# Hybrid SSD and S5 block with gating, norms and output projection

A Trainium2 kernel in Tile, and a series of changes to it. Each change is traced through the code, then its result is given.

The kernel normalises 1088 tokens (1024 prompt, 64 sample), projects them, runs an S5 path and an eight-group SSD path, and ends with gated down-projections, an output projection and a final norm. `dense` builds each 128-channel tile from token blocks (3 by default) of 24 matmuls (hi/lo splits of both operands) in a `d` PSUM bank, and an `evac` closure empties it. `drive` interleaves a side generator such as `ssd` with these blocks by a credit count, and `flush` drains what is left. All matmuls pass through one `Ordered` wrapper, which keeps their issue order equal to code order. Data dependencies and slot releases between engines are tracked per tile, with a fixed number of slots per tag.

## The inputs

The reference program's inputs, by name, type and shape:

~~~text
x_prompt: float32 [1, 1024, 1024]
x_sample: float32 [8, 8, 1024]
state_conv: float32 [1, 8, 3, 4096]
state_ssm: float32 [1, 8, 32, 64, 128]
state_s5_re: float32 [1, 8, 64, 64]
state_s5_im: float32 [1, 8, 64, 64]
norm_w: float32 [1, 1024]
w_in: float32 [1, 1024, 10272]
conv_w: float32 [1, 4, 4096]
conv_b: float32 [1, 4096]
dt_bias: float32 [1, 32]
A_log: float32 [1, 32]
D_ssd: float32 [1, 32]
ssd_norm_w: float32 [1, 2048]
w_down_ssd: float32 [1, 2048, 1024]
lam_re: float32 [1, 64, 64]
lam_im: float32 [1, 64, 64]
log_dt: float32 [1, 64]
B_re: float32 [1, 64, 64, 16]
B_im: float32 [1, 64, 64, 16]
C_re: float32 [1, 64, 16, 64]
C_im: float32 [1, 64, 16, 64]
D_s5: float32 [1, 1024]
w_glu: float32 [1, 1024, 1024]
b_glu: float32 [1, 1024]
w_down_s5: float32 [1, 1024, 1024]
w_out: float32 [1, 1024, 1024]
final_norm_w: float32 [1024]
~~~

## The kernel

This version passes the check below. Parts that the changes do not touch are left out, as marked.

~~~python
import math
from contextlib import ExitStack
from itertools import chain
import numpy as np
import concourse.bacc as bacc
import concourse.bass as bass
import concourse.tile as tile
from concourse import mybir
from concourse.bass_utils import run_bass_kernel_spmd
F32 = mybir.dt.float32
F32R = mybir.dt.float32r
I32 = mybir.dt.int32
AF = mybir.ActivationFunctionType
ALU = mybir.AluOpType
MUL, ADD, SUB, MAX, MIN = ALU.mult, ALU.add, ALU.subtract, ALU.max, ALU.min
P = 128
TOK = 1088
BLOCKS = ((0, 512), (512, 288), (800, 288))
HALF, QTR = 544, 272
RAW, SQ = 4, 5
RATE_S5, RATE_SSD = 1.7, 1.65
WARM = 8
EPS = 1e-6
NOSYNC = mybir.DependencyInfo(mybir.DependencyClass.NoSync, mybir.DependencyReason.DATA)
NEG = -1e30
W_GLU, W_DS5, W_DSSD, W_OUT = 80, 88, 96, 112
C_ID, C_TRI, C_NEG, C_STRI, C_SNEG, C_SBLK, C_SB8, C_EYE, C_ONE, C_R4, C_S3 = 0, 128, 256, 384, 448, 512, 576, 584, 600, 728, 732
NCONST = 736
K_NW, K_CW, K_CB, K_SNW, K_BG, K_DS, K_D5, K_DTB, K_AL, K_FW = 0, 8, 136, 168, 184, 192, 208, 216, 248, 280
NPACK = 288
class Ordered:
    def __init__(self, tc, engine):
        self.tc, self.engine, self.last, self.filler = tc, engine, None, None
    def __getattr__(self, name):
        f = getattr(self.engine, name)
        def call(*args, **kw):
            ins = f(*args, **kw).ins
            if self.last is not None:
                self.tc.add_manual_dep(ins, self.last.name, NOSYNC, reason="order")
            self.last = ins
            if self.filler:
                filler, self.filler = self.filler, None
                next(filler, None)
                self.filler = filler
        return call
class Kernel:
    def __init__(self, ctx, tc, a):
        self.ctx, self.tc, self.a, self.nc = ctx, tc, a, tc.nc
        self.n = 0
        self.pe = Ordered(tc, tc.nc.tensor)
        self.sync0 = Ordered(tc, tc.nc.sync)
        self.side = []
        self.credit = 0.0
        self.sums = None
    def pool(self, name, side=None, **kw):
        p = self.tc.tile_pool(name=name, bufs=1, side=side, reuse_waits="tile", **kw)
        return p
    def name(self, s):
        self.n += 1
        return f"{s}_{self.n}"
    def t(self, pool, shape, tag, bufs=1, dt=F32):
        return pool.tile(shape, dt, tag=tag, bufs=bufs, name=self.name(tag))
    def mm(self, *args, **kw):
        self.pe.matmul(*args, **kw)
    def tr(self, *args):
        self.pe.transpose(*args)
    def psum(self, tag):
        bufs = {"d": 3, "t": 2, "y": 2, "s": 1}[tag]
        return self.pp.tile([P, 512], F32, tag=tag, bufs=bufs, name=self.name("ps" + tag))
    def rsqrt_steps(self, pool, v, shape, tag, V):
        y = self.t(pool, shape, tag + "y")
        w = self.t(pool, shape, tag + "w")
        V.tensor_scalar(y.bitcast(I32), v.bitcast(I32), 1, None, op0=ALU.logical_shift_right)
        yield y
        V.tensor_scalar(y.bitcast(I32), y.bitcast(I32), -1, 0x5F3759DF, op0=MUL, op1=ADD)
        yield y
        V.tensor_scalar(v, v, -0.5, None, op0=MUL)
        yield y
        for _ in range(3):
            V.tensor_tensor(w, v, y, op=MUL)
            yield y
            V.tensor_tensor(w, w, y, op=MUL)
            yield y
            V.scalar_tensor_tensor(y, w, 1.5, y, op0=ADD, op1=MUL)
            yield y
    def rsqrt(self, pool, v, shape, tag, V=None):
        for y in self.rsqrt_steps(pool, v, shape, tag, V or self.nc.vector):
            pass
        return y
    def weights(self, idx, sync=None, S=None, V=None, width=P):
        nc = self.nc
        raw = self.t(self.wp, [P, 8, width], "raw", 2)
        hi = self.t(self.wp, [P, 8, width], "whi", 2, F32R)
        lo = self.t(self.wp, [P, 8, width], "wlo", 2, F32R)
        (sync or nc.sync).dma_start(raw, self.a["wt"][idx] if idx is not None else self.a["wdt"])
        if S is None:
            self.split((hi, lo, raw), nc.scalar, nc.vector)
        return hi, lo, raw
    @staticmethod
    def split(w, S, V):
        hi, lo, raw = w
        S.copy(hi, raw)
        V.tensor_tensor(lo, raw, hi.bitcast(F32), op=SUB)
    def dense(self, idx, xh, xl, evac, width=P, blocks=BLOCKS, w=None):
        wh, wl, _ = w or self.weights(idx, width=width)
        n = 8
        for bi, (b0, nb) in enumerate(blocks):
            ps = self.psum("d")
            for k in range(n):
                for j, (l, m) in enumerate(((wh, xh), (wl, xh), (wh, xl))):
                    self.mm(ps[:width, :nb], l[:, k % 8], m[k][:, b0:b0 + nb],
                            start=k == 0 and j == 0, stop=k == n - 1 and j == 2)
            evac(bi, b0, nb, ps[:width, :nb])
            yield nb * len(blocks) / TOK if len(blocks) > 1 else 1
    def drive(self, main, rate=0.0):
        for part in main:
            self.credit += rate * (part or 1)
            while self.credit >= 1:
                self.credit -= 1
                self.stage()
    def stage(self):
        while self.side:
            try:
                next(self.side[0])
                return True
            except StopIteration:
                self.side.pop(0)
        return False
    def flush(self):
        while self.stage():
            pass
        self.credit = 0.0
    def cmul_steps(self, E, tmp, shape, ore, oim, ar, ai, br, bi, tag="cm"):
        for o, x, y, op in ((ore, br, bi, SUB), (oim, bi, br, ADD)):
            t1 = self.t(tmp, shape, tag + "1")
            t2 = self.t(tmp, shape, tag + "2")
            E.tensor_tensor(t1, ar, x, op=MUL)
            yield
            E.tensor_tensor(t2, ai, y, op=MUL)
            yield
            E.tensor_tensor(o, t1, t2, op=op)
            yield
    def cmul(self, *args, **kw):
        for _ in self.cmul_steps(*args, **kw):
            pass
    def setup(self):
# ... lines 147 to 151 left out
        self.dp = ctx.enter_context(self.tc.tile_pool(name="dram", bufs=1, space=bass.MemoryType.DRAM))
# ... lines 153 to 160 left out
        for nm, sh in (("cs", [32, TOK]), ("yz", [16, P, TOK]), ("ssq", [8, TOK]), ("rs", [8, TOK]),
                       ("sz5", [8, P, TOK]), ("ta", [8, P, TOK]), ("tb", [8, P, TOK]), ("mb", [8, P, TOK])):
            self.d[nm] = [self.dp.tile(sh[1:], F32, tag=f"{nm}{i}", name=f"d_{nm}{i}") for i in range(sh[0])] \
                if len(sh) == 3 else self.dp.tile(sh, F32, tag=nm, name=f"d_{nm}")
    def zt(self):
        return self.t(self.sg, [P, 512], "zt", 3)
    def norm_in(self, tiles, dst, V, params):
        nc, a, pk = self.nc, self.a, self.pk
        S, G = Ordered(self.tc, nc.scalar), Ordered(self.tc, nc.gpsimd)
# ... lines 170 to 173 left out
        W = HALF // 4
# ... lines 175 to 177 left out
        def weight(j, cuts=(0, 8)):
            ws[j] = [self.t(self.wp, [P, 8, P], tag, 2, dt) for tag, dt in (("whi", F32R), ("wlo", F32R), ("raw", F32))]
            for k in zip(cuts, cuts[1:]):
                sync.dma_start(ws[j][2][:, slice(*k)], a["wt"][tiles[j]][:, slice(*k)])
                yield
        def weight_split(j, k0, k1):
            wh, wl, wr = (x[:, k0:k1] for x in ws[j])
            S.copy(wh, wr)
            V.tensor_tensor(wl, wr, wh.bitcast(F32), op=SUB)
        def product(j, h, k):
            wh, wl, _ = ws[j]
            for b in range(2):
                if k == 0:
                    bank[j, h, b] = self.psum("tdyddtyd"[4 * h + 2 * (j % 2) + b])
                for i, (l, m) in enumerate(((wh, self.hh), (wl, self.hh), (wh, self.hl))):
                    self.mm(bank[j, h, b][:, :QTR], l[:, k], m[k][:, part(h, b)], start=k + i == 0, stop=k == 7 and i == 2)
        def pair(j, h, lag):
            for k in range(8 + lag):
# ... lines 196 to 208 left out
                yield
        def some(g, n):
            for _ in range(n):
                next(g, None)
        with ExitStack() as st:
# ... lines 214 to 223 left out
            def load(h, k):
                xr[h, k] = self.t(p0, [P, HALF], "x", 16)
                sync.dma_start(xr[h, k], a["xt"][:, k, sl(h)])
            def split_hi(k, h):
                S.activation(self.hh[k][:, sl(h)], xr[h, k], AF.Copy, scale=nw(k))
            def split_lo(k, h):
                V.scalar_tensor_tensor(self.hl[k][:, sl(h)], xr[h, k], nw(k), self.hh[k][:, sl(h)].bitcast(F32), op0=MUL, op1=SUB)
            def square(k, h, E):
                t = sq[h, k] = self.t(p0, [P, HALF], "sq", SQ)
                if E is S:
                    S.activation(t, xr[h, k], AF.Square)
                else:
                    E.tensor_tensor(t, xr[h, k], xr[h, k], op=MUL)
            def add(k, h):
                if k == 0 and h:
                    acc[h] = self.psum("s")
                for j in range(4):
                    self.mm(acc[h][32 * j:32 * j + 32, :W], on, sq[h, k][:, W * j:W * j + W], start=k == 0, stop=k == 7)
            def norms(h):
                v = self.t(p0, [P, W], "v")
                V.tensor_scalar(v, acc[h][:, :W], 1.0 / 1024, EPS, op0=MUL, op1=ADD)
                rs = self.rsqrt(p0, v, [P, W], "r", V)
                half[h] = self.t(p0, [P, 4, W], "sq", SQ)
                V.tensor_tensor(half[h], rs.unsqueeze(1).to_broadcast([P, 4, W]),
                                self.cn[:, C_R4:C_R4 + 4].unsqueeze(2).to_broadcast([P, 4, W]), op=MUL)
            def spread(h, b):
                ps = self.psum("s")
                self.mm(ps[:, :QTR], self.ones, half[h][:, 2 * b:2 * b + 2].rearrange("p j w -> p (j w)"), start=True, stop=True)
                S.copy(rsb[:, part(h, b)], ps[:, :QTR])
            def gates(h, js):
                todo = []
                for j in js:
                    for b in range(2):
                        z, th = raw[j, h, b], self.zt()[:, :QTR]
                        G.tensor_tensor(z, z, rsb[:, part(h, b)], op=MUL)
                        S.activation(th, z, AF.Tanh, scale=0.5)
                        todo.append((z, th, dst[j][:, part(h, b)]))
                        if len(todo) > 1:
                            gate(*todo.pop(0))
                        yield
                gate(*todo.pop())
            def gate(z, th, out):
                V.scalar_tensor_tensor(z, th, 1.0, z, op0=ADD, op1=MUL)
                sync.dma_start(out, z)
            def finish(h):
                def scale(k):
                    (G if h and k % 2 else V).tensor_tensor(xr[h, k], xr[h, k], rsb[:, sl(h)], op=MUL)
                scale(0)
                scale(1)
                for k in range(8):
                    if k < 6:
                        scale(k + 2)
                    split_hi(k, h)
                    split_lo(k, h)
                    yield
# ... lines 279 to 308 left out
            A = pair(0, 0, 2)
# ... lines 310 to 319 left out
            A = pair(0, 1, 2)
# ... lines 321 to 336 left out
            A = pair(2, 0, 4)
            some(A, 1)
            gt = gates(0, (0, 1))
            for k in range(1, 12):
                some(A, 1)
                some(gt, 1)
                if k in (7, 8):
                    spread(1, k - 7)
            some(A, 9)
            fA = finish(0)
            gt = chain(gates(1, (0, 1)), gates(0, (2, 3)), gates(1, (2, 3)))
            A = pair(2, 1, 4)
            some(weight(4), 1)
            some(weight(5), 1)
            for k in range(12):
                some(A, 1)
                some(fA, 1)
                some(gt, k < 5)
                if k == 8:
                    weight_split(4, 0, 2)
                    weight_split(4, 2, 8)
            some(A, 9)
            weight_split(5, 0, 2)
            weight_split(5, 2, 8)
            for _ in finish(1):
                pass
            some(gt, 99)
        V.filler = None
        yield
        for h in range(2):
            yield from pair(4, h, 4)
    def decays(self, p):
        nc, pk, cn = self.nc, self.pk, self.cn
        V, S = nc.vector, nc.scalar
        W = 288
# ... lines 372 to 374 left out
        if True:
# ... lines 376 to 434 left out
            tots = self.psum("y")
            self.mm(tots[:64, :32], cn[:64, C_SBLK:C_SBLK + 64], da[:64, 256:], start=True, stop=True)
            V.tensor_tensor(self.dec[:64, 256:], tots[:64, :32], self.ncs[:64, 256:], op=ADD)
            S.activation(self.dec[:, :256], self.dec[:, :256], AF.Exp)
            S.activation(self.dec[:64, 256:], self.dec[:64, 256:], AF.Exp)
            ts = self.psum("s")
            self.mm(ts[:, :256], self.ones[:64], dab.rearrange("p b h -> p (b h)"), start=True, stop=True)
            S.activation(self.etots, ts[:, :256], AF.Exp)
            yield
    def conv_tile(self, p, idx, mt, out):
        nc = self.nc
        V, S, G = nc.vector, nc.scalar, nc.gpsimd
        xp = self.t(p, [P, 1115], "xp", 2)
        sv = xp[:, 1027:].rearrange("p (b t) -> p b t", t=11)
        G.tensor_copy(xp[:, 0:3], self.cso[:, mt, 0])
        G.tensor_copy(sv[:, :, 0:3], self.cso[:, mt, 1:9])
        def evac(bi, b0, nb, ps):
            if bi < 2:
                S.copy(xp[:, 3 + b0:3 + b0 + nb], ps)
            else:
                S.copy(xp[:, 3 + b0:1027], ps[:, :224])
                S.copy(sv[:, :, 3:11], ps[:, 224:].rearrange("p (b t) -> p b t", t=8))
                G.tensor_copy(self.cso[:, mt, 0], xp[:, 1024:1027])
                G.tensor_copy(self.cso[:, mt, 1:9], sv[:, :, 8:11])
                xc = self.t(p, [P, 1115], "xc", 8)
                cw = lambda j: self.cwh[:, mt * 4 + j:mt * 4 + j + 1]
                W = 1112
                S.activation(xc[:, :W], xp[:, 3:], AF.Identity, bias=self.cwh[:, 128 + mt:129 + mt], scale=cw(3))
                for j in (2, 1, 0):
                    V.scalar_tensor_tensor(xc[:, :W], xp[:, j:j + W], cw(j), xc[:, :W], op0=MUL, op1=ADD)
                S.activation(xp[:, :W], xc[:, :W], AF.Tanh)
                V.scalar_tensor_tensor(xc[:, :W], xp[:, :W], 1.0, xc[:, :W], op0=ADD, op1=MUL)
                out.append(xc)
        yield from self.dense(idx, self.hh, self.hl, evac)
    def gate_tile(self, p, idx, out):
        nc = self.nc
        sz = self.t(p, [P, TOK], "sz", 3)
        out.append(sz)
        def evac(bi, b0, nb, ps):
            th = self.zt()
            nc.scalar.activation(th[:, :nb], ps, AF.Tanh, scale=0.5)
            nc.vector.scalar_tensor_tensor(sz[:, b0:b0 + nb], th[:, :nb], 1.0, ps, op0=ADD, op1=MUL)
        yield from self.dense(idx, self.hh, self.hl, evac)
    def silu_evac(self, dst, b0, ps, sync=None):
        nc, nb = self.nc, ps.shape[1]
        th = self.zt()
        nc.scalar.activation(th[:, :nb], ps, AF.Tanh, scale=0.5)
        nc.vector.scalar_tensor_tensor(th[:, :nb], th[:, :nb], 1.0, ps, op0=ADD, op1=MUL)
        (sync or nc.sync).dma_start(dst[:, b0:b0 + nb], th[:, :nb])
    def silu_out(self, idx, dst):
        yield from self.dense(idx, self.hh, self.hl, lambda bi, b0, nb, ps: self.silu_evac(dst, b0, ps))
    def tanh_out(self, idx, dst):
        nc = self.nc
        def evac(bi, b0, nb, ps):
            th = self.zt()
            nc.scalar.activation(th[:, :nb], ps, AF.Tanh, scale=0.5)
            nc.sync.dma_start(dst[:, b0:b0 + nb], th[:, :nb])
        yield from self.dense(idx, self.hh, self.hl, evac)
    def ssd(self, p, g, xcs, szs):
        nc, a = self.nc, self.a
        V, S, G = nc.vector, nc.scalar, nc.gpsimd
# ... lines 496 to 502 left out
        def prepare(c):
            smp = c == 8
            L = 64 if smp else P
            hc = c * 32 + 4 * g
            cl = slice(c * P, c * P + L)
            ea = self.t(p, [P, 4, L], "bca", 2)
            nc.sync.dma_start(ea, self.d["cs"][4 * g:4 * g + 4, cl].partition_broadcast(P))
            if smp:
                xs = []
                for src in (x0, x1, Bc, Cc):
                    d = self.t(p, [P, 64], "xsm", 4)
                    G.tensor_copy(d.rearrange("p (b t) -> p b t", t=8),
                                  src[:, 1027:].rearrange("p (b t) -> p b t", t=11)[:, :, :8])
                    xs.append(d)
            else:
                xs = [s[:, cl] for s in (x0, x1, Bc, Cc)]
            pt = self.psum("t")
            for j in range(3):
                self.tr(pt[:L, j * P:(j + 1) * P], xs[j], self.ident)
            self.mm(pt[:L, 384:384 + L], xs[2], xs[3], start=True, stop=True)
            m = self.t(p, [P, 4, L], "msk", 2)
            ng = self.cn[:64, C_SNEG:C_SNEG + 64] if smp else self.neg
            V.tensor_tensor(m[:L], ea[:L], ng.unsqueeze(1).to_broadcast([L, 4, L]), op=ADD)
            for h in range(4):
                S.activation(m[:L, h], m[:L, h], AF.Exp, bias=self.ncs[:L, hc + h:hc + h + 1])
            bt = None if smp else self.t(p, [P, P], "bt", 2)
            if not smp:
                S.copy(bt, pt[:, 256:384])
            xdt = self.t(p, [P, 256], "xdt", 2)
            V.tensor_tensor(h4(xdt[:L]), h4(pt[:L, :256]), self.dt[:L, hc:hc + 4].unsqueeze(2).to_broadcast([L, 4, 64]), op=MUL)
            xd = self.t(p, [P, 256], "xd", 2)
            G.tensor_tensor(h4(xd[:L]), h4(xdt[:L]), self.dec[:L, hc:hc + 4].unsqueeze(2).to_broadcast([L, 4, 64]), op=MUL)
            V.tensor_tensor(m[:L], m[:L], pt[:L, 384:384 + L].unsqueeze(1).to_broadcast([L, 4, L]), op=MUL)
            if c > 0:
                S.activation(ea, ea, AF.Exp)
                G.tensor_tensor(ea, ea, xs[3].unsqueeze(1).to_broadcast([P, 4, L]), op=MUL)
            bx = smp and [stack(h, pt[:, 256:384], xd) for h in range(2)]
            chunk[c] = (L, hc, cl, xs, ea, m, bt, xdt, xd, bx)
        def stack(h, bs, xd):
            own, other, last = (slice(32 * q, 32 * q + 32) for q in (h, 1 - h, 2))
            b3, x3 = self.t(p, [96, P], "b3", 2, F32R), self.t(p, [96, 256], "x3", 2, F32R)
            S.copy(b3[own], bs[own])
            S.copy(b3[last], bs[own])
            V.tensor_tensor(b3[other], bs[own], b3[own].bitcast(F32), op=SUB)
            S.copy(x3[own], xd[own])
            S.copy(x3[other], xd[own])
            V.tensor_tensor(x3[last], xd[own], x3[own].bitcast(F32), op=SUB)
            bx = self.t(p, [96, 4, P], "bx", 2, F32R)
            V.tensor_tensor(bx, b3.bitcast(F32).unsqueeze(1).to_broadcast([96, 4, P]),
                            self.cn[:96, C_S3:C_S3 + 4].unsqueeze(2).to_broadcast([96, 4, P]), op=MUL)
            return bx, x3
        def outputs(c):
            L, hc, cl, xs, ea, m, bt, xdt, xd, bx = chunk[c]
            smp = c == 8
            if not smp:
                sp = self.psum("s")
                self.mm(sp[:, :256], bt, xd, start=True, stop=True)
                new = self.t(p, [P, 256], "st", 2)
                if c == 0:
                    V.tensor_copy(new, sp[:, :256])
                else:
                    V.tensor_tensor(h4(new), h4(state[0]), self.etot[:, hc:hc + 4].unsqueeze(2).to_broadcast([P, 4, 64]), op=MUL)
                    V.tensor_tensor(new, new, sp[:, :256], op=ADD)
            for q in range(2):
                yp = self.psum("y")
                two = [(2 * q + hh, yp[64 * hh:64 * hh + 64, :L]) for hh in range(2)]
                hs = lambda h: slice(64 * h, 64 * h + 64)
                for h, o in two:
                    self.mm(o, xdt[:L, hs(h)], m[:L, h], start=True, stop=c == 0)
                if smp:
                    for b in range(8):
                        for h, o in two:
                            self.mm(o[:, 8 * b:8 * b + 8], s0[:, b, hs(h)], ea[:, h, 8 * b:8 * b + 8], start=False, stop=b == 7)
                elif c > 0:
                    for h, o in two:
                        self.mm(o, state[0][:, hs(h)], ea[:, h], start=False, stop=True)
                V.scalar_tensor_tensor(ys[q][:, cl], xs[q], self.pk[:, K_DS + 2 * g + q:K_DS + 2 * g + q + 1], yp[:, :L], op0=MUL, op1=ADD)
            if not smp:
                state[0] = new
                if c == 7:
                    nc.sync.dma_start(a["ssm_p"][g], new)
                return
            et = self.etots.rearrange("p (b h) -> p b h", h=32)[:, :, 4 * g:4 * g + 4]
            s4 = s0.rearrange("p b (h q) -> p b h q", h=4)
            G.tensor_tensor(s4, s4, et.unsqueeze(3).to_broadcast([P, 8, 4, 64]), op=MUL)
        def round_(r):
            bx, x3 = chunk[8][-1][r]
            for tag, b in (("s", 0), ("t", 2)):
                sp = self.psum(tag)
                for j in range(2):
                    self.mm(sp[:, 256 * j:256 * j + 256], bx[:, b + j], x3, start=True, stop=True)
                sv = s0[:, 4 * r + b:4 * r + b + 2].rearrange("p b q -> p (b q)")
                V.tensor_tensor(sv, sv, sp, op=ADD)
        prepare(0)
        yield
        for c in range(9):
            if c < 8:
                prepare(c + 1)
                yield
            if c == 0 and self.sums:
                self.sums()
                yield
            outputs(c)
            yield
        for q in range(2):
            V.scalar_tensor_tensor(ys[q], ys[q], 0.5, szs[q], op0=MUL, op1=MUL)
            nc.sync.dma_start(self.d["yz"][2 * g + q], ys[q])
            S.activation(xcs[q][:, :TOK], ys[q], AF.Square)
        for r in range(2):
            round_(r)
            yield
        nc.sync.dma_start(a["ssm_s"][g], s0)
        def sums():
            ps = self.psum("s")
            for j in range(4):
                for q in range(2):
                    self.mm(ps[32 * j:32 * j + 32, :272], self.ones[:, :32], xcs[q][:, 272 * j:272 * j + 272], start=q == 0, stop=q == 1)
            r = self.zt()[:, :272]
            S.copy(r, ps[:, :272])
            for j in range(4):
                nc.sync.dma_start(self.d["ssq"][g:g + 1, 272 * j:272 * j + 272], r[32 * j:32 * j + 1])
        self.sums = sums
    def s5_params(self, p, px, V):
        nc, a = self.nc, self.a
        G = nc.gpsimd
        prm = self.t(p, [P, 3, 32], "prm")
        self.sync0.dma_start(prm, a["s5p"])
        bp = self.t(px, [P, 2, 32, 16], "bp")
# ... lines 631 to 687 left out
        def reduce(x):
            n = tm("rn", 32)
            V.tensor_scalar(n, x, 1.0 / two_pi, 12582912.0, op0=MUL, op1=ADD)
            yield
            V.tensor_scalar(n, n, 12582912.0, None, op0=SUB)
            yield
            for c in (c1, c2, c3):
                V.scalar_tensor_tensor(x, n, -c, x, op0=MUL, op1=ADD)
                yield
# ... lines 697 to 794 left out
    def u_tile(self, p, i):
        nc = self.nc
        S = nc.scalar
        ub = self.t(p, [P, 8, 136], "ub", 1)
        def evac(bi, b0, nb, ps):
            npr = min(nb, 1024 - b0)
            S.copy(ub[:, :, 8 + b0 // 8:8 + (b0 + npr) // 8], ps[:, :npr].rearrange("p (c j) -> p j c", j=8))
            if npr < nb:
                S.copy(ub[:, :, 0:8], ps[:, npr:].rearrange("p (c j) -> p j c", j=8))
                nc.sync.dma_start(self.ud[i].rearrange("(j k) g c -> (k g) j c", j=8), ub)
        yield from self.dense(48 + i, self.hh, self.hl, evac)
    def s5(self, p):
        nc, a = self.nc, self.a
        V, S, G = nc.vector, nc.scalar, nc.gpsimd
        B = [dict() for _ in range(9)]
        def kernels(i):
# ... lines 811 to 813 left out
            gd = self.dp.tile([P, 240], F32, tag=f"gd{i}", name=f"d_gd{i}")
# ... lines 815 to 817 left out
            CA = self.t(p, [P, 2, 4, 9, 16], "CA", 3)
# ... lines 819 to 855 left out
        def inputs(i):
            b = B[i]
            ps4 = slice(4 * i, 4 * i + 4)
            U = b["U"] = self.t(p, [P, 8, 136], "U", 2)
# ... lines 860 to 903 left out
        def outputs(i):
            b = B[i]
            yb = self.t(p, [P, 8, 136], "yb")
            CAf, Tp, U, Sb = b["CA"], b["Tp"], b["U"], b["Sb"]
            for q in range(4):
                ps = [self.psum("y") for _ in range(2)]
                for e in range(2):
                    self.mm(ps[e][:, :136], Tp[:, 2 * q + e], U[:, 2 * q + e], start=True, stop=False)
                for r in range(2):
                    for e in range(2):
                        rs = slice(64 * e, 64 * e + 64)
                        self.mm(ps[e][:, :136], CAf[rs, r, q, 16:], Sb[rs, r, q, :136], start=False, stop=r == 1)
                for e in range(2):
                    S.copy(yb[:, 2 * q + e], ps[e][:, :136])
                yield
            nc.sync.dma_start(self.yd[i], yb)
        def run(g, n=99):
            for _, _ in zip(range(n), g):
                yield
# ... lines 923 to 942 left out
    def gelu_tile(self, p, i):
        nc = self.nc
        V, S = nc.vector, nc.scalar
        yl = self.t(p, [P, 8, 136], "yl", 2)
        nc.sync.dma_start(yl, self.yd[i].rearrange("(i k) g c -> (k g) i c", i=8))
        yg = self.t(p, [P, TOK], "yg", 1)
        S.activation(yg[:, :1024].rearrange("p (c j) -> p j c", j=8), yl[:, :, 8:], AF.Gelu_apprx_tanh)
        S.activation(yg[:, 1024:].rearrange("p (c j) -> p j c", j=8), yl[:, :, :8], AF.Gelu_apprx_tanh)
        S.copy(self.yh[i], yg)
        V.tensor_tensor(self.yl[i], yg, self.yh[i].bitcast(F32), op=SUB)
    def glu(self, p, gh, gl):
        nc, pk = self.nc, self.pk
        V, S, G = nc.vector, nc.scalar, nc.gpsimd
        bh = self.t(p, [P, 8], "bh")
        V.tensor_scalar(bh, pk[:, K_BG:K_BG + 8], 0.5, None, op0=MUL)
        for m in range(8):
# ... lines 959 to 962 left out
            G.tensor_tensor(sz, sz, y, op=MUL)
            def evac(bi, b0, nb, ps):
                sl = slice(b0, b0 + nb)
                t = self.zt()[:, :nb]
                S.activation(t, ps, AF.Tanh, scale=0.5, bias=bh[:, m:m + 1])
                V.scalar_tensor_tensor(t, t, 1.0, sz[:, sl], op0=ADD, op1=MUL)
                S.activation(gh[m][:, sl], t, AF.Copy, scale=0.25)
                V.scalar_tensor_tensor(gl[m][:, sl], t, 0.25, gh[m][:, sl].bitcast(F32), op0=MUL, op1=SUB)
            yield from self.dense(W_GLU + m, self.yh, self.yl, evac)
    def down_s5(self, gh, gl):
        nc = self.nc
        for m in range(8):
            def evac(bi, b0, nb, ps):
                sl = slice(b0, b0 + nb)
                tb = self.zt()[:, :nb]
                nc.sync.dma_start(tb, self.d["tb"][m][:, sl])
                nc.vector.scalar_tensor_tensor(tb, tb, 1.0, ps, op0=ADD, op1=MUL)
                nc.sync.dma_start(self.d["mb"][m][:, sl], tb)
            yield from self.dense(W_DS5 + m, gh, gl, evac)
    def group_norms(self, p):
        nc = self.nc
        V = nc.vector
        v = self.t(p, [P, 68], "gv")
        flat = lambda d: d.rearrange("g t -> (g t)").rearrange("(p c) -> p c", c=68)
        nc.sync.dma_start(v, flat(self.d["ssq"]))
        V.tensor_scalar(v, v, 1.0 / 256, EPS, op0=MUL, op1=ADD)
        r = self.rsqrt(p, v, [P, 68], "gn")
        nc.sync.dma_start(flat(self.d["rs"]), r)
    def yn_block(self, p, t0, hs, ls):
        nc = self.nc
        V, S = nc.vector, nc.scalar
# ... lines 994 to 1006 left out
    def down_ssd(self, p, t0, yn, mh, ml):
        nc = self.nc
        V, S = nc.vector, nc.scalar
        for m in range(8):
# ... lines 1011 to 1014 left out
            for half in range(2):
                wh, wl, _ = self.weights(W_DSSD + 2 * m + half)
                for q in range(2):
                    qs = slice(QTR * q, QTR * q + QTR)
                    for k in range(8):
                        yh, yl = (c[8 * half + k][:, qs] for c in yn)
                        for j, (l, r) in enumerate(((wh, yh), (wl, yh), (wh, yl))):
                            self.mm(ps[q][:, :QTR], l[:, k], r, start=half + k + j == 0, stop=half == 1 and k == 7 and j == 2)
                    if half == 1:
                        V.scalar_tensor_tensor(ta[:, qs], ta[:, qs], 1.0, ps[q][:, :QTR], op0=ADD, op1=MUL)
                        V.tensor_tensor(ta[:, qs], ta[:, qs], mb[:, qs], op=ADD)
                        S.activation(mh[m][:, qs], ta[:, qs], AF.Copy, scale=0.5)
                        V.scalar_tensor_tensor(ml[m][:, qs], ta[:, qs], 0.5, mh[m][:, qs].bitcast(F32), op0=MUL, op1=SUB)
                    yield
    def out_proj(self, p, t0, mh, ml, last):
        nc, a = self.nc, self.a
        V, S, G = nc.vector, nc.scalar, nc.gpsimd
        xo = [self.t(p, [P, 8, QTR], "xo", 2) for _ in range(2)]
        for q in range(2):
            nc.sync.dma_start(xo[q], a["xt"][:, :, t0 + QTR * q:t0 + QTR * q + QTR])
        acc = [None, None]
        W = QTR // 4
        todo = []
        def add(q, m, sq):
            if m == 0:
                acc[q] = self.psum("y")
            for j in range(4):
                self.mm(acc[q][32 * j:32 * j + 32, :W], self.ones[:, :32], sq[:, W * j:W * j + W], start=m == 0, stop=m == 7)
        def finish(q):
            v = self.t(p, [P, W], "fv", 2)
            V.tensor_scalar(v, acc[q][:, :W], 1.0 / 1024, EPS, op0=MUL, op1=ADD)
            rs = self.rsqrt(p, v, [P, W], "fr")
            ex = self.t(p, [P, 4, W], "fx")
            V.tensor_tensor(ex, rs.unsqueeze(1).to_broadcast([P, 4, W]),
                            self.cn[:, C_R4:C_R4 + 4].unsqueeze(2).to_broadcast([P, 4, W]), op=MUL)
            yield
            rp = self.psum("t")
            self.mm(rp[:, :QTR], self.ones, ex.rearrange("p j w -> p (j w)"), start=True, stop=True)
            rc = self.zt()
            S.copy(rc[:, :QTR], rp[:, :QTR])
            for i in (5, 0, 1, 2, 6, 3, 4, 7):
                fw, o = self.pk[:, K_FW + i:K_FW + i + 1], xo[q][:, i]
                if i < 5:
                    V.scalar_tensor_tensor(o, o, fw, rp[:, :QTR], op0=MUL, op1=MUL)
                else:
                    G.tensor_scalar(o, o, fw, 1.0, op0=MUL, op1=MUL)
                    G.tensor_tensor(o, o, rc[:, :QTR], op=MUL)
                nc.sync.dma_start(a["y"][:, i, t0 + QTR * q:t0 + QTR * q + QTR], o)
        ws = {}
        order = [(m, q) for m in range(8) for q in range(2)]
        if last:
            order[12:] = [(6, 0), (7, 0), (6, 1), (7, 1)]
        for m, q in order:
            if m not in ws:
                ws[m] = self.weights(W_OUT + m)
            def evac(_, b0, nb, ps):
                o = xo[q][:, m]
                V.tensor_tensor(o, o, ps, op=ADD)
                sq = self.zt()
                S.activation(sq[:, :nb], o, AF.Square)
                if todo:
                    add(*todo.pop())
                todo.append((q, m, sq))
            yield from self.dense(None, mh, ml, evac, blocks=((QTR * q, QTR),), w=ws[m])
            if last and (m, q) == (6, 1):
                first = finish(0)
                next(first)
        if last:
            for _ in first:
                pass
        def end():
            add(*todo.pop())
            for q in (1,) if last else (0, 1):
                f = finish(q)
                next(f)
                yield
                for _ in f:
                    pass
        self.ending = end()
    def build(self):
        nc, a = self.nc, self.a
        self.setup()
        right, left = ExitStack(), ExitStack()
        self.hp = right.enter_context(self.pool("hT", side="right"))
        self.ud = [self.dp.tile([P, 8, 136], F32, tag=f"ud{i}", name=f"d_ud{i}") for i in range(8)]
        self.yd = [self.dp.tile([P, 8, 136], F32, tag=f"yd{i}", name=f"d_yd{i}") for i in range(8)]
        p = left.enter_context(self.pool("s5", side="left"))
        V = Ordered(self.tc, nc.vector)
# ... lines 1103 to 1112 left out
        for i in range(8):
            if i == 0:
                self.side = [self.s5(py)]
            self.drive(self.u_tile(py, i), RATE_S5 if i else 0.67)
        for m in range(8):
            self.drive(self.tanh_out(64 + m, self.d["ta"][m]), RATE_S5)
        self.flush()
        left.close()
        p = left.enter_context(self.pool("ssd", side="left"))
        self.cso = self.t(p, [P, 32, 9, 3], "cso")
        nc.sync.dma_start(self.cso, a["cst"])
        self.cwh = self.t(p, [P, 160], "cwh")
        nc.vector.tensor_scalar(self.cwh, self.pk[:, K_CW:K_CW + 160], 0.5, None, op0=MUL)
        dec = self.decays(p)
        for _ in range(3):
            next(dec)
        self.side = [dec]
        for g in range(8):
            xcs, szs = [], []
            for j in range(4):
                self.drive(self.conv_tile(p, 6 * g + j, (2 * g, 2 * g + 1, 16 + g, 24 + g)[j], xcs), RATE_SSD)
            for j in range(2):
                self.drive(self.gate_tile(p, 6 * g + 4 + j, szs), RATE_SSD)
            self.flush()
            self.side = [self.ssd(p, g, xcs, szs)]
        nc.sync.dma_start(a["conv"], self.cso)
        for m in range(5):
            self.drive(self.tanh_out(72 + m, self.d["tb"][m]), RATE_SSD)
        self.flush()
        self.sums()
        left.close()
        p = left.enter_context(self.pool("y5", side="left"))
        self.yh = [self.t(p, [P, TOK], f"yh{k}", dt=F32R) for k in range(8)]
        self.yl = [self.t(p, [P, TOK], f"yl{k}", dt=F32R) for k in range(8)]
        with ExitStack() as st:
            p = st.enter_context(self.pool("y5x", side="left"))
# ... lines 1149 to 1153 left out
        pg = right.enter_context(self.pool("y5g", side="right"))
        gh = [self.t(pg, [P, TOK], f"gh{k}", dt=F32R) for k in range(8)]
        gl = [self.t(pg, [P, TOK], f"gl{k}", dt=F32R) for k in range(8)]
        with ExitStack() as st:
# ... lines 1158 to 1181 left out
def _consts():
    c = np.zeros((P, NCONST), np.float32)
    i = np.arange(P)
    c[:, C_ID:C_ID + P] = np.eye(P)
    tri = i[:, None] <= i[None, :]
    c[:, C_TRI:C_TRI + P] = tri
    c[:, C_NEG:C_NEG + P] = np.where(tri, 0.0, NEG)
    j = np.arange(64)
    same = j[:, None] // 8 == j[None, :] // 8
    st = same & (j[:, None] <= j[None, :])
    c[:64, C_STRI:C_STRI + 64] = st
    c[:64, C_SNEG:C_SNEG + 64] = np.where(st, 0.0, NEG)
    c[:64, C_SBLK:C_SBLK + 64] = same
    c[:64, C_SB8:C_SB8 + 8] = j[:, None] // 8 == np.arange(8)[None, :]
    c[:, C_EYE:C_EYE + 16] = (i % 16)[:, None] == np.arange(16)[None, :]
    c[:, C_ONE:C_ONE + P] = 1.0
    c[:96, C_S3:C_S3 + 4] = (i[:96] % 32)[:, None] // 8 == np.arange(4)[None, :]
    c[:, C_R4:C_R4 + 4] = i[:, None] == 32 * np.arange(4)[None, :]
    return c
_PERM = (np.arange(8)[:, None, None] * 128 + np.arange(8)[None, None, :] * 16 + np.arange(16)[None, :, None]).reshape(-1)
def _tiles(w):
    K, M = w.shape
    return w.reshape(K // P, P, M // P, P).transpose(2, 1, 0, 3)
def _pairs(v):
    r = v.reshape((32, 2) + v.shape[1:])
    return np.ascontiguousarray(r.transpose((1, 2, 0) + tuple(range(3, r.ndim))).reshape((P, 32) + v.shape[2:]))
def host_in(x_prompt, x_sample, state_conv, state_ssm, state_s5_re, state_s5_im, norm_w, w_in,
            conv_w, conv_b, dt_bias, A_log, D_ssd, ssd_norm_w, w_down_ssd, lam_re, lam_im, log_dt,
# ... lines 1210 to 1226 left out
    pk[:, K_CW:K_CW + 128] = f(conv_w)[0].reshape(4, 32, P).transpose(2, 1, 0).reshape(P, 128)
    pk[:, K_CB:K_CB + 32] = col(f(conv_b)[0])
    pk[:, K_SNW:K_SNW + 16] = col(f(ssd_norm_w)[0])
    pk[:, K_BG:K_BG + 8] = col(f(b_glu)[0][_PERM])
    pk[:, K_DS:K_DS + 16] = col(np.repeat(f(D_ssd)[0], 64))
    pk[:, K_D5:K_D5 + 8] = col(f(D_s5)[0])
    pk[:, K_FW:K_FW + 8] = col(f(final_norm_w))
    pk[:, K_DTB:K_DTB + 32] = f(dt_bias)[0][None]
    pk[:, K_AL:K_AL + 32] = f(A_log)[0][None]
    grp = lambda v: _pairs(f(v)[0])
    s5p = np.stack([grp(lam_re), grp(lam_im), _pairs(np.repeat(f(log_dt)[0][:, None], 64, axis=1))], axis=1)
    s5b = np.stack([grp(B_re), grp(B_im)], axis=1)
    s5c = np.stack([_pairs(f(c)[0].transpose(0, 2, 1)) for c in (C_re, C_im)], axis=1)
    s5s = np.stack([_pairs(f(s)[0].transpose(1, 2, 0)) for s in (state_s5_re, state_s5_im)], axis=1)
    cst = np.zeros((P, 32, 9, 3), np.float32)
    cst[:, :, 1:] = f(state_conv)[0].reshape(8, 3, 32, P).transpose(3, 2, 0, 1)
    s0 = np.ascontiguousarray(f(state_ssm)[0].reshape(8, 8, 256, P).transpose(1, 3, 0, 2))
    x = np.concatenate([f(x_prompt).reshape(1024, 1024), f(x_sample).reshape(64, 1024)])
    xt = x.T.reshape(8, P, TOK).transpose(1, 0, 2)
    return {"wt": wt, "wdt": wdt, "xt": xt, "cn": _consts(), "pk": pk, "cst": cst, "s0": s0,
            "s5p": s5p, "s5b": s5b, "s5c": s5c, "s5s": s5s}
_OUTS = {"y": (P, 8, TOK), "conv": (P, 32, 9, 3), "ssm_p": (8, P, 256), "ssm_s": (8, P, 8, 256), "s5o": (P, 2, 32, 9)}
def host_out(r):
    y = np.asarray(r["y"]).transpose(2, 1, 0).reshape(TOK, 1024)
    cv = np.asarray(r["conv"]).transpose(2, 3, 1, 0).reshape(9, 3, 4096)
    sp = np.asarray(r["ssm_p"]).transpose(0, 2, 1).reshape(1, 1, 32, 64, P)
    ss = np.asarray(r["ssm_s"]).transpose(2, 0, 3, 1).reshape(1, 8, 32, 64, P)
    s5 = np.asarray(r["s5o"]).reshape(2, 64, 2, 32, 9).transpose(2, 4, 3, 0, 1).reshape(2, 9, 64, 64)
    c = np.ascontiguousarray
    return (c(y[:1024].reshape(1, 1024, 1024)), c(y[1024:].reshape(8, 8, 1024)), c(cv[:1][None]), c(sp),
            c(s5[0, 8:][None]), c(s5[1, 8:][None]), c(cv[1:][None]), c(ss), c(s5[0, :8][None]), c(s5[1, :8][None]))
def build(tc, nc, a, **kw):
    with ExitStack() as ctx:
        Kernel(ctx, tc, a).build(**kw)
def kernel(**inputs):
    arrays = {k: np.ascontiguousarray(v) for k, v in host_in(**inputs).items()}
    nc = bacc.Bacc("TRN2", target_bir_lowering=False, num_devices=1)
    a = {k: nc.dram_tensor(k, v.shape, mybir.dt.from_np(v.dtype), kind="ExternalInput").ap() for k, v in arrays.items()}
    for k, s in _OUTS.items():
        a[k] = nc.dram_tensor(k, s, F32, kind="ExternalOutput").ap()
    with tile.TileContext(nc) as tc:
        build(tc, nc, a)
    r = run_bass_kernel_spmd(nc, [arrays], core_ids=[0])
    return host_out(r.results[0])
~~~

## The check

Each version is built for the chip and then run in the instruction-level simulator with its race detector on. The run must end, and the outputs must be finite and agree with the reference within bounds. A version can fail by a data race (a PSUM bank conflict among them), a semaphore race, a deadlock, NaN or inf, wrong values, a read of memory that it has not written, or a refusal by the build. The simulator fills memory that was never written with NaN and refuses most reads of bytes that still belong to an earlier tile. Tile gives a tile its slot at its first write; tiles of one tag take their slots in the order in which the code first writes them, while other ready work may be reordered; a deadlock over slots is found when the kernel is built.

## Change 1, to the kernel above

~~~diff
--- before.py
+++ after.py
@@ -51,7 +51,6 @@
         self.sync0 = Ordered(tc, tc.nc.sync)
         self.side = []
         self.credit = 0.0
-        self.sums = None
     def pool(self, name, side=None, **kw):
         p = self.tc.tile_pool(name=name, bufs=1, side=side, reuse_waits="tile", **kw)
         return p
@@ -111,10 +110,10 @@
                     self.mm(ps[:width, :nb], l[:, k % 8], m[k][:, b0:b0 + nb],
                             start=k == 0 and j == 0, stop=k == n - 1 and j == 2)
             evac(bi, b0, nb, ps[:width, :nb])
-            yield nb * len(blocks) / TOK if len(blocks) > 1 else 1
+            yield
     def drive(self, main, rate=0.0):
-        for part in main:
-            self.credit += rate * (part or 1)
+        for _ in main:
+            self.credit += rate
             while self.credit >= 1:
                 self.credit -= 1
                 self.stage()
@@ -599,29 +598,25 @@
             if c < 8:
                 prepare(c + 1)
                 yield
-            if c == 0 and self.sums:
-                self.sums()
-                yield
             outputs(c)
             yield
         for q in range(2):
             V.scalar_tensor_tensor(ys[q], ys[q], 0.5, szs[q], op0=MUL, op1=MUL)
             nc.sync.dma_start(self.d["yz"][2 * g + q], ys[q])
-            S.activation(xcs[q][:, :TOK], ys[q], AF.Square)
+            S.activation(szs[q], ys[q], AF.Square)
         for r in range(2):
             round_(r)
             yield
         nc.sync.dma_start(a["ssm_s"][g], s0)
-        def sums():
-            ps = self.psum("s")
-            for j in range(4):
-                for q in range(2):
-                    self.mm(ps[32 * j:32 * j + 32, :272], self.ones[:, :32], xcs[q][:, 272 * j:272 * j + 272], start=q == 0, stop=q == 1)
-            r = self.zt()[:, :272]
-            S.copy(r, ps[:, :272])
-            for j in range(4):
-                nc.sync.dma_start(self.d["ssq"][g:g + 1, 272 * j:272 * j + 272], r[32 * j:32 * j + 1])
-        self.sums = sums
+        ps = self.psum("s")
+        for j in range(4):
+            for q in range(2):
+                self.mm(ps[32 * j:32 * j + 32, :272], self.ones[:, :32], szs[q][:, 272 * j:272 * j + 272], start=q == 0, stop=q == 1)
+        r = self.zt()[:, :272]
+        S.copy(r, ps[:, :272])
+        for j in range(4):
+            nc.sync.dma_start(self.d["ssq"][g:g + 1, 272 * j:272 * j + 272], r[32 * j:32 * j + 1])
+        yield
     def s5_params(self, p, px, V):
         nc, a = self.nc, self.a
         G = nc.gpsimd
@@ -1139,7 +1134,6 @@
         for m in range(5):
             self.drive(self.tanh_out(72 + m, self.d["tb"][m]), RATE_SSD)
         self.flush()
-        self.sums()
         left.close()
         p = left.enter_context(self.pool("y5", side="left"))
         self.yh = [self.t(p, [P, TOK], f"yh{k}", dt=F32R) for k in range(8)]
~~~

The change runs the `ssq` sums at the end of each group's `ssd` instead of inside the next group's, squares `ys[q]` into `szs[q]` instead of `xcs[q]`, and credits `drive` equally per block. Two things are to be checked: whether the `sums` matmuls precede the `gate_tile` write that reuses a `sz` slot, and whether every group's sums, including the last, are emitted before `left.close()`.

The printed body of `ssd` yields 21 times: once after `prepare(0)`, eight times after `prepare(c + 1)`, nine after `outputs(c)`, twice after `round_(r)`, once after the sums. `flush` zeroes the credit, each tile has 3 blocks, and each block adds 1.65. After block 13, the first of the first `gate_tile`, the total is 21.45, so 21 stages have run and the sums are traced.

Tag `sz` has 3 slots. Two hold the running group's `szs`; the first new tile takes the third, which is unused or belongs to a group flushed earlier. The second new tile is first written in the `evac` of block 16. The multiply, the `Square` into `szs[q]` and the matmuls that read it all stand before that line, so the slot is released by earlier work.

For g = 7 the loop leaves `self.side = [self.ssd(p, g, xcs, szs)]`. Five `tanh_out` tiles give 15 blocks, or 24 stages, and `flush` runs `stage` until `side` is empty before `left.close()`. The sums are part of the generator, so all eight groups emit theirs. Equal credits match the old total at the end of each tile and stay below it inside the tile, so no S5 stage runs earlier than before.

Verdict: it passes the check.

Result: the version passed the check.

## Change 2, on top of change 1

~~~diff
--- before.py
+++ after.py
@@ -18,7 +18,7 @@
 BLOCKS = ((0, 512), (512, 288), (800, 288))
 HALF, QTR = 544, 272
 RAW, SQ = 4, 5
-RATE_S5, RATE_SSD = 1.7, 1.65
+RATE_S5, RATE_SSD = 1.7, 1.5
 WARM = 8
 EPS = 1e-6
 NOSYNC = mybir.DependencyInfo(mybir.DependencyClass.NoSync, mybir.DependencyReason.DATA)
@@ -603,7 +603,7 @@
         for q in range(2):
             V.scalar_tensor_tensor(ys[q], ys[q], 0.5, szs[q], op0=MUL, op1=MUL)
             nc.sync.dma_start(self.d["yz"][2 * g + q], ys[q])
-            S.activation(szs[q], ys[q], AF.Square)
+            S.activation(xcs[q][:, :TOK], ys[q], AF.Square)
         for r in range(2):
             round_(r)
             yield
~~~

The change lowers `RATE_SSD` from 1.65 to 1.5 and writes the squares of `ys[q]` into `xcs[q][:, :TOK]` instead of `szs[q]`. Two things are to be checked: whether the matmuls that produce `ssq` read the tile that holds those squares, and whether `ssd` finishes with `szs` before `gate_tile` of the next group needs that `sz` slot.

`S.activation(xcs[q][:, :TOK], ys[q], AF.Square)` puts the squares into `xcs[q]`, and no later line of `ssd` reads that tile. The matmuls below it still take `szs[q][:, 272 * j:272 * j + 272]`. The last write to `szs[q]` is in `gate_tile`, which stores `(th + 1) * ps`; the multiply into `ys[q]` only reads it. `ssq` therefore receives the sum of 256 gate values per token instead of the sum of 256 squares.

These bytes are written and the reads are ordered, so no unwritten memory is read and no race appears. `group_norms` scales this sum by 1/256, adds `EPS` and stores its `rsqrt` in `rs`.

At 1.5 credits per block, block 14 brings the 21st and last stage of `ssd`. The second `gate_tile` of the next group first writes its `sz` tile in block 16, so the three slots suffice.

The convolution and state outputs do not use `ssq`. The group-norm factors are wrong for every token, so both the prompt and the sample part of `y` are wrong.

Verdict: it gives wrong values.

Result: the version gave wrong values.

~~~text
output 0 (1, 1024, 1024): relative error 1.792e-01 (under 2e-2 is asked for); farthest at (0, 341, 960): -0.7155839800834656 for 1.2596242427825928
output 1 (8, 8, 1024): relative error 4.112e-01 (under 2e-2 is asked for); farthest at (3, 1, 747): -1.135013461112976 for 0.9846952557563782
output 2 (1, 1, 3, 4096): relative error 4.349e-07 (under 2e-2 is asked for); farthest at (0, 0, 0, 1137): 2.6799380779266357 for 2.679941177368164
output 3 (1, 1, 32, 64, 128): relative error 2.351e-06 (under 2e-2 is asked for); farthest at (0, 0, 14, 11, 38): 1.0211113691329956 for 1.0211213827133179
output 4 (1, 1, 64, 64): relative error 2.321e-05 (under 2e-2 is asked for); farthest at (0, 0, 18, 2): 0.699256420135498 for 0.6992216110229492
[cut]
~~~

## Change 3, to the kernel above

~~~diff
--- before.py
+++ after.py
@@ -18,11 +18,13 @@
 BLOCKS = ((0, 512), (512, 288), (800, 288))
 HALF, QTR = 544, 272
 RAW, SQ = 4, 5
-RATE_S5, RATE_SSD = 1.7, 1.65
+EARLY = 5
+RATE_S5, RATE_SSD = 1.55, 1.65
 WARM = 8
 EPS = 1e-6
 NOSYNC = mybir.DependencyInfo(mybir.DependencyClass.NoSync, mybir.DependencyReason.DATA)
 NEG = -1e30
+STORES = {2: ((0, 2), (2, 4), (4, 6), (6, 8)), 5: ((0, 1), (5, 6), (1, 3), (6, 7), (3, 5), (7, 8))}
 W_GLU, W_DS5, W_DSSD, W_OUT = 80, 88, 96, 112
 C_ID, C_TRI, C_NEG, C_STRI, C_SNEG, C_SBLK, C_SB8, C_EYE, C_ONE, C_R4, C_S3 = 0, 128, 256, 384, 448, 512, 576, 584, 600, 728, 732
 NCONST = 736
@@ -101,12 +103,14 @@
         hi, lo, raw = w
         S.copy(hi, raw)
         V.tensor_tensor(lo, raw, hi.bitcast(F32), op=SUB)
-    def dense(self, idx, xh, xl, evac, width=P, blocks=BLOCKS, w=None):
+    def dense(self, idx, xh, xl, evac, width=P, blocks=BLOCKS, w=None, mid=None):
         wh, wl, _ = w or self.weights(idx, width=width)
         n = 8
         for bi, (b0, nb) in enumerate(blocks):
             ps = self.psum("d")
             for k in range(n):
+                if mid and k == 4:
+                    mid()
                 for j, (l, m) in enumerate(((wh, xh), (wl, xh), (wh, xl))):
                     self.mm(ps[:width, :nb], l[:, k % 8], m[k][:, b0:b0 + nb],
                             start=k == 0 and j == 0, stop=k == n - 1 and j == 2)
@@ -1032,35 +1036,39 @@
         xo = [self.t(p, [P, 8, QTR], "xo", 2) for _ in range(2)]
         for q in range(2):
             nc.sync.dma_start(xo[q], a["xt"][:, :, t0 + QTR * q:t0 + QTR * q + QTR])
-        acc = [None, None]
+        acc, rp, rc = [None, None], {}, {}
         W = QTR // 4
         todo = []
+        sync = Ordered(self.tc, nc.sync)
+        if last:
+            V, S = Ordered(self.tc, V), Ordered(self.tc, S)
         def add(q, m, sq):
             if m == 0:
                 acc[q] = self.psum("y")
             for j in range(4):
                 self.mm(acc[q][32 * j:32 * j + 32, :W], self.ones[:, :32], sq[:, W * j:W * j + W], start=m == 0, stop=m == 7)
-        def finish(q):
+        def norm(q):
             v = self.t(p, [P, W], "fv", 2)
             V.tensor_scalar(v, acc[q][:, :W], 1.0 / 1024, EPS, op0=MUL, op1=ADD)
-            rs = self.rsqrt(p, v, [P, W], "fr")
-            ex = self.t(p, [P, 4, W], "fx")
-            V.tensor_tensor(ex, rs.unsqueeze(1).to_broadcast([P, 4, W]),
-                            self.cn[:, C_R4:C_R4 + 4].unsqueeze(2).to_broadcast([P, 4, W]), op=MUL)
-            yield
-            rp = self.psum("t")
-            self.mm(rp[:, :QTR], self.ones, ex.rearrange("p j w -> p (j w)"), start=True, stop=True)
-            rc = self.zt()
-            S.copy(rc[:, :QTR], rp[:, :QTR])
-            for i in (5, 0, 1, 2, 6, 3, 4, 7):
-                fw, o = self.pk[:, K_FW + i:K_FW + i + 1], xo[q][:, i]
-                if i < 5:
-                    V.scalar_tensor_tensor(o, o, fw, rp[:, :QTR], op0=MUL, op1=MUL)
-                else:
-                    G.tensor_scalar(o, o, fw, 1.0, op0=MUL, op1=MUL)
-                    G.tensor_tensor(o, o, rc[:, :QTR], op=MUL)
-                nc.sync.dma_start(a["y"][:, i, t0 + QTR * q:t0 + QTR * q + QTR], o)
-        ws = {}
+            for rs[q] in self.rsqrt_steps(p, v, [P, W], "fr", V):
+                yield
+        def spread(q):
+            rp[q] = self.psum("t")
+            for j in range(4):
+                self.mm(rp[q][:, W * j:W * j + W], self.ones[32 * j:32 * j + 32], rs[q][32 * j:32 * j + 32], start=True, stop=True)
+        def result(q, n):
+            for i in range(n):
+                o = xo[q][:, i]
+                V.scalar_tensor_tensor(o, o, self.pk[:, K_FW + i:K_FW + i + 1], rp[q][:, :QTR], op0=MUL, op1=MUL)
+            rc[q] = self.zt()
+            S.copy(rc[q][:, :QTR], rp[q][:, :QTR])
+            for i in range(n, 8):
+                o = xo[q][:, i]
+                G.tensor_scalar(o, o, self.pk[:, K_FW + i:K_FW + i + 1], 1.0, op0=MUL, op1=MUL)
+                G.tensor_tensor(o, o, rc[q][:, :QTR], op=MUL)
+            for i in STORES[n]:
+                sync.dma_start(a["y"][:, slice(*i), t0 + QTR * q:t0 + QTR * q + QTR], xo[q][:, slice(*i)])
+        ws, rs, first = {}, {}, []
         order = [(m, q) for m in range(8) for q in range(2)]
         if last:
             order[12:] = [(6, 0), (7, 0), (6, 1), (7, 1)]
@@ -1070,26 +1078,31 @@
             def evac(_, b0, nb, ps):
                 o = xo[q][:, m]
                 V.tensor_tensor(o, o, ps, op=ADD)
+                for _ in chain(*first):
+                    pass
                 sq = self.zt()
                 S.activation(sq[:, :nb], o, AF.Square)
                 if todo:
                     add(*todo.pop())
                 todo.append((q, m, sq))
-            yield from self.dense(None, mh, ml, evac, blocks=((QTR * q, QTR),), w=ws[m])
-            if last and (m, q) == (6, 1):
-                first = finish(0)
-                next(first)
-        if last:
-            for _ in first:
-                pass
+            def mid():
+                add(*todo.pop())
+                if m == 6:
+                    first.append(norm(0))
+                    for _ in zip(range(EARLY), first[0]):
+                        pass
+            yield from self.dense(None, mh, ml, evac, blocks=((QTR * q, QTR),), w=ws[m], mid=mid if last and m > 5 and q else None)
         def end():
+            if last:
+                spread(0)
+                result(0, 2)
             add(*todo.pop())
             for q in (1,) if last else (0, 1):
-                f = finish(q)
-                next(f)
-                yield
-                for _ in f:
+                for _ in norm(q):
                     pass
+                yield
+                spread(q)
+                result(q, 5)
         self.ending = end()
     def build(self):
         nc, a = self.nc, self.a
~~~

The change splits `finish` into `norm`, `spread` and `result`, starts `norm(0)` inside a matmul group, replaces the `C_R4` mask with four 32-row matmuls, and groups the stores. Two things are to be checked: whether `spread` gives each token its `rs[q]` value exactly once, and whether `spread(0)` reads the single-buffered `fry` tile before `norm(1)` overwrites it.

`add` multiplies by `self.ones[:, :32]`, so all 32 rows of strip j in `acc[q]`, and hence of `rs[q]`, are equal. `spread` sums those 32 rows against ones: each token gets 32 times its value. That fault would show only when outputs are compared.

The same four matmuls fail earlier. Their stationary operands start at partitions 0, 32, 64 and 96 with K = 32, so they occupy four row tiles. Each writes 68 columns on all 128 partitions of `rp[q]`, one bank. The Trainium skill's page "TensorE: Matmul & The Clock Gate" states that such tiles run concurrently, starting about 4 ns apart. Its page "PSUM — Partial Sum Buffer" forbids different row tiles in one bank and quadrant at once; disjoint columns do not help. `self.mm` adds only `NOSYNC` edges, and Tile gives two TensorE instructions queue order only, so no wait separates j = 0 from j = 1. The second matmul races with the first during the run.

The `fry` slot holds: `spread(0)` precedes `norm(1)` in `end`, whose first write of the next `fry` tile waits for those reads.

Verdict: it fails with a data race.

Result: the version failed with a data race.

~~~text
PsumBankConflict: PSUM bank conflict (core 0): PE WRITE(pst_2689_17305) and the earlier PE WRITE(pst_2689_17305) both use PSUM bank 1, partitions 0-31, and nothing orders them: the earlier instruction is PE instruction #10284 and engine PE is only synchronized with PE instructions through #10207. PSUM collision: two Tensor Engine matmuls from different row tiles (stationary operands at SBUF partitions 0 and 32, tiling mode 32x128) write the same PSUM bank quadrant (partitions 0-127 and 0-127) without ordering. The PE array runs different row tiles of one tiling mode concurrently; on trn2 this is NRT error 1004 (PSUM_COLLISION) at 4 or more fp32 columns per matmul and silently wrong sums at 1-2 columns. Order the two with a semaphore wait, or put them on different banks. (neuron-cc's scheduler fences such pairs, in a pass concourse does not run; Tile serializes the accesses to each PSUM bank.)
[cut]
~~~

## Change 4, to the kernel above

~~~diff
--- before.py
+++ after.py
@@ -18,11 +18,13 @@
 BLOCKS = ((0, 512), (512, 288), (800, 288))
 HALF, QTR = 544, 272
 RAW, SQ = 4, 5
-RATE_S5, RATE_SSD = 1.7, 1.65
+EARLY = 5
+RATE_S5, RATE_SSD = 1.55, 1.65
 WARM = 8
 EPS = 1e-6
 NOSYNC = mybir.DependencyInfo(mybir.DependencyClass.NoSync, mybir.DependencyReason.DATA)
 NEG = -1e30
+STORES = {3: ((0, 2), (2, 4), (4, 6), (6, 8)), 5: ((0, 1), (5, 6), (1, 3), (6, 7), (3, 5), (7, 8))}
 W_GLU, W_DS5, W_DSSD, W_OUT = 80, 88, 96, 112
 C_ID, C_TRI, C_NEG, C_STRI, C_SNEG, C_SBLK, C_SB8, C_EYE, C_ONE, C_R4, C_S3 = 0, 128, 256, 384, 448, 512, 576, 584, 600, 728, 732
 NCONST = 736
@@ -101,12 +103,14 @@
         hi, lo, raw = w
         S.copy(hi, raw)
         V.tensor_tensor(lo, raw, hi.bitcast(F32), op=SUB)
-    def dense(self, idx, xh, xl, evac, width=P, blocks=BLOCKS, w=None):
+    def dense(self, idx, xh, xl, evac, width=P, blocks=BLOCKS, w=None, mid=None):
         wh, wl, _ = w or self.weights(idx, width=width)
         n = 8
         for bi, (b0, nb) in enumerate(blocks):
             ps = self.psum("d")
             for k in range(n):
+                if mid and k == 4:
+                    mid()
                 for j, (l, m) in enumerate(((wh, xh), (wl, xh), (wh, xl))):
                     self.mm(ps[:width, :nb], l[:, k % 8], m[k][:, b0:b0 + nb],
                             start=k == 0 and j == 0, stop=k == n - 1 and j == 2)
@@ -1032,35 +1036,39 @@
         xo = [self.t(p, [P, 8, QTR], "xo", 2) for _ in range(2)]
         for q in range(2):
             nc.sync.dma_start(xo[q], a["xt"][:, :, t0 + QTR * q:t0 + QTR * q + QTR])
-        acc = [None, None]
+        acc, rp, rc = [None, None], {}, {}
         W = QTR // 4
         todo = []
+        V, S, sync = (Ordered(self.tc, e) for e in (V, S, nc.sync))
         def add(q, m, sq):
             if m == 0:
                 acc[q] = self.psum("y")
             for j in range(4):
                 self.mm(acc[q][32 * j:32 * j + 32, :W], self.ones[:, :32], sq[:, W * j:W * j + W], start=m == 0, stop=m == 7)
-        def finish(q):
+        def norm(q):
             v = self.t(p, [P, W], "fv", 2)
             V.tensor_scalar(v, acc[q][:, :W], 1.0 / 1024, EPS, op0=MUL, op1=ADD)
-            rs = self.rsqrt(p, v, [P, W], "fr")
-            ex = self.t(p, [P, 4, W], "fx")
-            V.tensor_tensor(ex, rs.unsqueeze(1).to_broadcast([P, 4, W]),
+            for rs in self.rsqrt_steps(p, v, [P, W], "fr", V):
+                yield
+            ex[q] = self.t(p, [P, 4, W], "fx", 2)
+            V.tensor_tensor(ex[q], rs.unsqueeze(1).to_broadcast([P, 4, W]),
                             self.cn[:, C_R4:C_R4 + 4].unsqueeze(2).to_broadcast([P, 4, W]), op=MUL)
-            yield
-            rp = self.psum("t")
-            self.mm(rp[:, :QTR], self.ones, ex.rearrange("p j w -> p (j w)"), start=True, stop=True)
-            rc = self.zt()
-            S.copy(rc[:, :QTR], rp[:, :QTR])
-            for i in (5, 0, 1, 2, 6, 3, 4, 7):
+        def spread(q):
+            rp[q] = self.psum("t")
+            self.mm(rp[q][:, :QTR], self.ones, ex[q].rearrange("p j w -> p (j w)"), start=True, stop=True)
+        def result(q, n):
+            rc[q] = self.zt()
+            S.copy(rc[q][:, :QTR], rp[q][:, :QTR])
+            for i in range(8):
                 fw, o = self.pk[:, K_FW + i:K_FW + i + 1], xo[q][:, i]
-                if i < 5:
-                    V.scalar_tensor_tensor(o, o, fw, rp[:, :QTR], op0=MUL, op1=MUL)
+                if i < n:
+                    V.scalar_tensor_tensor(o, o, fw, rp[q][:, :QTR], op0=MUL, op1=MUL)
                 else:
                     G.tensor_scalar(o, o, fw, 1.0, op0=MUL, op1=MUL)
-                    G.tensor_tensor(o, o, rc[:, :QTR], op=MUL)
-                nc.sync.dma_start(a["y"][:, i, t0 + QTR * q:t0 + QTR * q + QTR], o)
-        ws = {}
+                    G.tensor_tensor(o, o, rc[q][:, :QTR], op=MUL)
+            for i in STORES[n]:
+                sync.dma_start(a["y"][:, slice(*i), t0 + QTR * q:t0 + QTR * q + QTR], xo[q][:, slice(*i)])
+        ws, ex, first = {}, {}, []
         order = [(m, q) for m in range(8) for q in range(2)]
         if last:
             order[12:] = [(6, 0), (7, 0), (6, 1), (7, 1)]
@@ -1070,26 +1078,31 @@
             def evac(_, b0, nb, ps):
                 o = xo[q][:, m]
                 V.tensor_tensor(o, o, ps, op=ADD)
+                for _ in chain(*first):
+                    pass
                 sq = self.zt()
                 S.activation(sq[:, :nb], o, AF.Square)
                 if todo:
                     add(*todo.pop())
                 todo.append((q, m, sq))
-            yield from self.dense(None, mh, ml, evac, blocks=((QTR * q, QTR),), w=ws[m])
-            if last and (m, q) == (6, 1):
-                first = finish(0)
-                next(first)
-        if last:
-            for _ in first:
-                pass
+            def mid():
+                add(*todo.pop())
+                if m == 6:
+                    first.append(norm(0))
+                    for _ in zip(range(EARLY), first[0]):
+                        pass
+            yield from self.dense(None, mh, ml, evac, blocks=((QTR * q, QTR),), w=ws[m], mid=mid if last and m > 5 and q else None)
         def end():
+            if last:
+                spread(0)
+                result(0, 3)
             add(*todo.pop())
             for q in (1,) if last else (0, 1):
-                f = finish(q)
-                next(f)
-                yield
-                for _ in f:
+                for _ in norm(q):
                     pass
+                yield
+                spread(q)
+                result(q, 5)
         self.ending = end()
     def build(self):
         nc, a = self.nc, self.a
~~~

The change splits `finish` into `norm`, `spread` and `result`, starts `norm(0)` inside a matmul group, groups the stores, and wraps `V`, `S` and `nc.sync` in `Ordered` for both token halves. Two things are to be checked: whether `acc[0]` holds all eight `add` contributions before `norm(0)` reads it, and whether the `Ordered` chains admit a schedule with the slots of `zt` and PSUM.

In the last call `order` ends with (6,0), (7,0), (6,1), (7,1). Each `evac` adds the previous square and pushes its own, so after (7,0) `acc[0]` has m = 0 to 6 and `todo` holds (0, 7). At `k == 4` of (6,1), `mid` runs `add(*todo.pop())`, the eighth contribution, and only then starts `norm(0)`. The vector read of `acc[0]` depends on those matmuls. They write a `y` bank, so the open group in its `d` bank is untouched.

All `Ordered` edges follow code order, and so do the first writes within a tag. A schedule exists if code order never exceeds a tag's slots. `zt` needs two of 3: a new square beside the one in `todo`, or `rc[0]` beside the last square. `acc` uses two `y` banks, `rp` at most two `t` banks, `dense` one `d` bank at a time. `ex` fits the two `fx` slots. `fry` and `frw` have one slot each, and `chain(*first)` drains `norm(0)` in the `evac` of (6,1), before `norm(1)`. The first half runs norm, spread and result per q within the same counts. Both lists in `STORES` cover columns 0 to 7 once, and the S5 stages that the lower `RATE_S5` delays are drained by `flush` before `left.close()`.

Verdict: it passes the check.

Result: the version passed the check.

## Change 5, on top of change 4

~~~diff
--- before.py
+++ after.py
@@ -24,7 +24,7 @@
 EPS = 1e-6
 NOSYNC = mybir.DependencyInfo(mybir.DependencyClass.NoSync, mybir.DependencyReason.DATA)
 NEG = -1e30
-STORES = {3: ((0, 2), (2, 4), (4, 6), (6, 8)), 5: ((0, 1), (5, 6), (1, 3), (6, 7), (3, 5), (7, 8))}
+STORES = {2: ((0, 2), (2, 4), (4, 6), (6, 8)), 5: ((0, 1), (5, 6), (1, 3), (6, 7), (3, 5), (7, 8))}
 W_GLU, W_DS5, W_DSSD, W_OUT = 80, 88, 96, 112
 C_ID, C_TRI, C_NEG, C_STRI, C_SNEG, C_SBLK, C_SB8, C_EYE, C_ONE, C_R4, C_S3 = 0, 128, 256, 384, 448, 512, 576, 584, 600, 728, 732
 NCONST = 736
@@ -1039,7 +1039,9 @@
         acc, rp, rc = [None, None], {}, {}
         W = QTR // 4
         todo = []
-        V, S, sync = (Ordered(self.tc, e) for e in (V, S, nc.sync))
+        sync = Ordered(self.tc, nc.sync)
+        if last:
+            V, S = Ordered(self.tc, V), Ordered(self.tc, S)
         def add(q, m, sq):
             if m == 0:
                 acc[q] = self.psum("y")
@@ -1095,7 +1097,7 @@
         def end():
             if last:
                 spread(0)
-                result(0, 3)
+                result(0, 2)
             add(*todo.pop())
             for q in (1,) if last else (0, 1):
                 for _ in norm(q):
~~~

The change wraps `V` and `S` in `Ordered` only in the last `out_proj` call, and gives the vector engine two instead of three tiles of `result(0, n)`, with `STORES` rekeyed. Two things are to be checked: whether the earlier half's instructions can be scheduled within their slots without those chains, and whether the `STORES[2]` slices store every column of `xo[0]` once, after its writes by `V` and `G`.

With `last` false, `V` and `S` stay `nc.vector` and `nc.scalar`, so data dependencies and slot waits order the earlier half. Tiles of one tag are first written in code order, so a later tile cannot take the slot that an earlier one needs. In code order `zt` holds at most two of 3 tiles (a new square and the one in `todo`), `acc` two `y` banks, `rp` at most two `t` banks, `ex` two `fx` slots. `norm(0)` last reads its single `fry` tile when it writes `ex[0]`, before `norm(1)` shifts into the next one. Every wait points to an earlier line, so no circle can close without the chains.

`STORES[2]` is (0,2), (2,4), (4,6), (6,8): columns 0 to 7, each once. In `result(0, 2)` `V` scales columns 0 and 1 and `G` columns 2 to 7, all before the store loop. Each `sync.dma_start` reads the slice of `xo[0]` just written and so depends on those writes. The other calls use key 5, which is still present.

Verdict: it passes the check.

Result: the version passed the check.
